# A change to a kernel

A Trainium2 kernel in Tile. Each change is traced through the code before it is run; then its result is given, and at the end why.

## The inputs

From the reference program:

~~~python
D_MODEL = 2048
BATCH = 1
SEQ = 256
DEPTH = 1
D_MIX = D_MODEL
RET_HEADS = 4
RET_DK = 256
RET_DV = 256
RET_CHUNK = 128
ROPE_BASE = 10000.0
NSA_HEADS = 8
NSA_KV_GROUPS = 2
NSA_HPG = NSA_HEADS // NSA_KV_GROUPS
NSA_DH = 128
CMP_LEN = 32
CMP_STRIDE = 16
SEL_LEN = 64
SEL_TOPK = 16
SEL_Q_BLOCK = 64
WIN = 512
WIN_Q_BLOCK = 128
N_BRANCH = 3
REL_BUCKETS = 32
REL_MAX_DIST = 128
D_FF = 5632
EPS = 1e-6
NEG = -1e30
FORCE = 1e4
RET_W = RET_HEADS * RET_DV
NSA_W = NSA_HEADS * NSA_DH
KV_W = NSA_KV_GROUPS * NSA_DH
IN_SPLITS = [RET_HEADS * RET_DK, RET_HEADS * RET_DK, RET_W, RET_W, NSA_W,
             KV_W, KV_W, KV_W, KV_W, KV_W, KV_W, NSA_HEADS * N_BRANCH]
D_IN = sum(IN_SPLITS)
kernel_name = "hymba_retnet_nsa_macaron_block"
_drawn_inputs = setup_inputs
def setup_inputs(seed: int = 0) -> dict:
    key = jax.random.key(seed)
    ks = jax.random.split(key, 24)
    f32 = jnp.float32
    def nrm(k, shape, scale):
        return jax.random.normal(k, shape, f32) * scale
    def gain(k, shape):
        return 1.0 + 0.05 * jax.random.normal(k, shape, f32)
    L, dh = CMP_LEN, NSA_DH
    return {
        "x": nrm(ks[0], (BATCH, SEQ, D_MODEL), 1.0),
        "ffn1_norm": gain(ks[1], (DEPTH, D_MODEL)),
        "ffn1_w1": nrm(ks[2], (DEPTH, D_MODEL, D_FF), D_MODEL ** -0.5),
        "ffn1_w3": nrm(ks[3], (DEPTH, D_MODEL, D_FF), D_MODEL ** -0.5),
        "ffn1_w2": nrm(ks[4], (DEPTH, D_FF, D_MODEL), D_FF ** -0.5),
        "mix_norm": gain(ks[5], (DEPTH, D_MODEL)),
        "w_in": nrm(ks[6], (DEPTH, D_MODEL, D_IN), D_MODEL ** -0.5),
        "ret_gn_gain": gain(ks[7], (DEPTH, RET_W)),
        "cmp_pe_k": nrm(ks[8], (DEPTH, L, dh), 0.1),
        "cmp_w1_k": nrm(ks[9], (DEPTH, L, dh, dh), (L * dh) ** -0.5),
        "cmp_w2_k": nrm(ks[10], (DEPTH, dh, dh), dh ** -0.5),
        "cmp_pe_v": nrm(ks[11], (DEPTH, L, dh), 0.1),
        "cmp_w1_v": nrm(ks[12], (DEPTH, L, dh, dh), (L * dh) ** -0.5),
        "cmp_w2_v": nrm(ks[13], (DEPTH, dh, dh), dh ** -0.5),
        "w_out": nrm(ks[14], (DEPTH, D_MIX, D_MODEL), D_MIX ** -0.5),
        "ffn2_norm": gain(ks[15], (DEPTH, D_MODEL)),
        "ffn2_w1": nrm(ks[16], (DEPTH, D_MODEL, D_FF), D_MODEL ** -0.5),
        "ffn2_w3": nrm(ks[17], (DEPTH, D_MODEL, D_FF), D_MODEL ** -0.5),
        "ffn2_w2": nrm(ks[18], (DEPTH, D_FF, D_MODEL), D_FF ** -0.5),
        "rel_bias": nrm(ks[19], (NSA_HEADS, REL_BUCKETS), 0.5),
        "final_norm": gain(ks[20], (D_MODEL,)),
    }
def setup_inputs(seed=0):
    import zlib
    import numpy as np
    out = dict(_drawn_inputs(seed))
    spreads = {}
    factors = {'ret_gn_gain': 3.027, 'cmp_pe_k': 31.297, 'cmp_pe_v': 3.189, 'ffn2_norm': 3.023}
    for name, (base, spread) in spreads.items():
        noise = np.random.default_rng([zlib.crc32(name.encode()), seed]).standard_normal(out[name].shape)
        drawn = base * np.exp(spread * noise) if base else spread * noise
        out[name] = __import__('jax').numpy.asarray(drawn.astype(out[name].dtype))
    for name, factor in factors.items():
        out[name] = (out[name] * factor).astype(out[name].dtype)
    return out
~~~

## The kernel

This version passes the check below.

~~~python
import numpy as np
import concourse.bass as bass
import concourse.tile as tile
from concourse import mybir
from concourse.masks import make_identity
F32 = mybir.dt.float32
F32R = mybir.dt.float32r
BF16 = mybir.dt.bfloat16
AF = mybir.ActivationFunctionType
ALU = mybir.AluOpType
AX = mybir.AxisListType
P = 128
D = 2048
S = 256
FF = 5632
KT = D // P
FB = FF // P
CH = 4
RH = 4
G = 2
HPG = 4
NCMP = 15
EPS = 1e-6
NEG = -1e30
WMAX = 1120
SCALE = 128 ** -0.5
WARM = 8
def _blocks_a(w, cols):
    n = len(cols)
    out = np.empty((n, 4, P, 4, 256), np.float32)
    for i, c in enumerate(cols):
        out[i] = w[:, c:c + 256].reshape(4, 4, P, 256).transpose(0, 2, 1, 3)
    return out.reshape(n * 4, P, 1024)
def _blocks_b(w, c0, rows=None):
    k = w.shape[0]
    return w[:, c0:c0 + 512].reshape(k // 256, 2, P, 512).transpose(0, 2, 1, 3).reshape(k // 256, P, 1024)
def _chunks(w):
    return np.concatenate([_blocks_b(w, 512 * c) for c in range(CH)])
def _layout(i):
    a = {}
    x = i["x"][0]
    a["x"] = np.ascontiguousarray(x)
    a["xt"] = np.ascontiguousarray(x.T.reshape(KT, P, S).transpose(1, 0, 2))
    for f in ("ffn1", "ffn2"):
        both = np.stack([i[f"{f}_{n}"][0].reshape(KT, P, FB, P) for n in ("w1", "w3")])
        first = both[:, :, :, :2].reshape(2, 8, 2, P, 2, P).transpose(1, 3, 2, 4, 0, 5).reshape(8, P, 1024)
        rest = both[:, :, :, 2:].reshape(2, CH, 4, P, FB - 2, P).transpose(4, 1, 3, 2, 0, 5).reshape(-1, P, 1024)
        a[f"{f}_w13"] = np.concatenate([first, rest])
        a[f"{f}_w2"] = _chunks(i[f"{f}_w2"][0])
    a["gains"] = np.ascontiguousarray(
        np.stack([i[n][0].reshape(KT, P).T for n in ("ffn1_norm", "mix_norm", "ffn2_norm")], axis=1))
    w = i["w_in"][0]
    cols = [5120, 5376, 5632, 6144] + [4096 + 256 * j for j in range(4)]
    for h in range(RH):
        cols += [256 * h, 1024 + 256 * h]
    a["win_a"] = _blocks_a(w, cols)
    vg = np.concatenate([w[:, 5888:6144], w[:, 6656:6680]], axis=1)
    a["win_vg"] = np.ascontiguousarray(vg.reshape(4, 4, P, 280).transpose(0, 2, 1, 3).reshape(4, P, 1120))
    a["win_vw"] = _blocks_a(w, [6400])
    a["win_b"] = np.concatenate([_blocks_b(w, c) for c in (2048, 2560, 3072, 3584)])
    wo = i["w_out"][0]
    a["wout"] = _chunks(np.concatenate([wo[1024:], wo[:1024]]))
    for n in "kv":
        a[f"cw1{n}"] = np.ascontiguousarray(
            i[f"cmp_w1_{n}"][0].reshape(2, 4, 4, P, P).transpose(1, 3, 2, 0, 4).reshape(4, P, 1024))
        a[f"cw2{n}"] = np.ascontiguousarray(i[f"cmp_w2_{n}"][0])
    a["pe"] = np.ascontiguousarray(np.stack([i["cmp_pe_k"][0].T, i["cmp_pe_v"][0].T], axis=1))
    a["gn"] = np.ascontiguousarray(i["ret_gn_gain"][0].reshape(8, P).T)
    a["fin"] = np.ascontiguousarray(i["final_norm"])
    a["relb"] = np.ascontiguousarray(np.tile(i["rel_bias"].T, (3, 1)))
    return a
def _bucket(n):
    n = np.maximum(n, 0)
    nf = np.maximum(n, 1).astype(np.float32)
    large = 16 + (np.log(nf / np.float32(16)) / np.float32(np.log(8.0)) * np.float32(16)).astype(np.int32)
    return np.where(n < 16, n, np.minimum(large, 31))
def _constants():
    import ml_dtypes
    c = {}
    half = 128
    inv = np.float32(10000.0) ** (-np.arange(half, dtype=np.float32) / np.float32(half))
    ang = np.arange(S, dtype=np.float32)[None, :] * inv[:, None].astype(np.float32)
    c["cs"] = np.stack([np.cos(ang), np.sin(ang)], axis=1).astype(np.float32)
    lg = np.log(1.0 - 2.0 ** (-5.0 - np.arange(RH)))
    d = np.arange(S)[None, :] - np.arange(P)[:, None]
    dec = np.where(d >= 0, np.exp(np.maximum(d, 0)[None] * lg[:, None, None]), 0.0) / 16.0
    c["dec"] = np.ascontiguousarray(dec.transpose(1, 0, 2)).astype(np.float32)
    r = np.arange(512) - 256
    oh = np.zeros((97, 512), np.float32)
    for part in range(3):
        oh[32 * part + _bucket(r), np.arange(512)] = (r >= 0)
    oh[96] = np.where(r < 0, NEG, 0.0)
    c["oh"] = np.stack([oh, oh[:, ::-1]], axis=1).astype(ml_dtypes.bfloat16)
    q = np.arange(P)[:, None]
    c["cmask"] = (q >= 16 * np.arange(16)[None, :] + 31).astype(np.float32)
    return c
class Weights:
    LOADS, SPLITS = 4, 2
    def __init__(self, nc, pool, specs):
        self.nc, self.pool, self.specs = nc, pool, specs
        self.raw, self.parts = {}, {}
        self.at = self.loaded = self.split = 0
        self.side = {}
    def pieces(self, j, n, parts):
        m = parts[j] if j < len(parts) else 1
        return [slice(n // m * i, n // m * (i + 1)) for i in range(m)]
    def load(self):
        ap, n = self.specs[self.loaded]
        t = self.pool.tile([P, WMAX], F32, tag="raw", bufs=self.LOADS, name="raw")
        for s in self.pieces(self.loaded, n, (2,)):
            self.nc.sync.dma_start(t[:, s], ap[:, s])
        self.raw[self.loaded] = t
        self.loaded += 1
    def divide(self, after=None):
        j = self.split
        while self.loaded <= j:
            self.load()
        _, n = self.specs[j]
        raw = self.raw.pop(j)
        hi = self.pool.tile([P, WMAX], F32R, tag="hi", bufs=3, name="hi")
        lo = self.pool.tile([P, WMAX], F32R, tag="lo", bufs=3, name="lo")
        for i, s in enumerate(self.pieces(j, n, (4, 4))):
            self.nc.scalar.copy(hi[:, s], raw[:, s])
            self.nc.vector.tensor_tensor(lo[:, s], raw[:, s], hi[:, s].bitcast(F32), op=ALU.subtract)
            if after:
                after(i)
        self.parts[j] = (hi, lo)
        self.split += 1
    def later(self, n, fn):
        self.side.setdefault(self.at + n, []).append(fn)
    def next(self):
        n = len(self.specs)
        while self.split < min(n, self.at + 1 + self.SPLITS):
            self.divide()
        while self.loaded < min(n, self.at + self.LOADS):
            self.load()
        for fn in self.side.pop(self.at, []):
            fn()
        got = self.parts.pop(self.at)
        self.at += 1
        return got
def program(tc, I, out):
    nc = tc.nc
    with (
        tc.tile_pool(name="keep", bufs=1) as keep,
        tc.tile_pool(name="wp", bufs=1) as wp,
        tc.tile_pool(name="st", bufs=2) as st,
        tc.tile_pool(name="ps", bufs=4, space=bass.MemoryType.PSUM) as pp,
        tc.tile_pool(name="dr", bufs=1, space=bass.MemoryType.DRAM) as dr,
    ):
        body(tc, nc, I, out, keep, wp, st, pp, dr)
def body(tc, nc, I, out, keep, wp, st, pp, dr):
    def ps(name):
        return pp.tile([P, 512], F32, tag="ps", name=name)
    def pm(name):
        return pp.tile([P, 512], F32, tag="pm", name=name)
    def tt(o, a, b, op):
        return nc.vector.tensor_tensor(o, a, b, op=op)
    specs = []
    def add(name, idx, n=1024):
        specs.append((I[name][idx], n))
    def add_pair(na, a, nb, b):
        for k in range(3):
            add(na, 4 * a + k)
        for k in range(3):
            add(nb, 4 * b + k)
        add(na, 4 * a + 3)
        add(nb, 4 * b + 3)
    def add_ffn(f):
        for t in range(FB * CH):
            add(f"{f}_w13", t)
        for t in range(CH * 22):
            add(f"{f}_w2", t)
    add_ffn("ffn1")
    add_pair("win_a", 0, "win_a", 1)
    for t in range(8, 16):
        add("win_a", t)
    for j, n in enumerate("kv"):
        for t in range(4):
            add("win_a", 16 + 4 * j + t)
            add(f"cw1{n}", t)
    for t in range(24, 32):
        add("win_a", t)
    for t in range(4):
        add("win_vg", t, 1120)
    for t in range(4):
        add("win_vw", t)
    for t in range(16):
        add("win_b", t)
    for h in range(RH):
        for t in range(8):
            add("win_a", 32 + 8 * h + t)
    for t in range(16, 32):
        add("win_b", t)
    for t in range(32):
        add("wout", t)
    add_ffn("ffn2")
    W = Weights(nc, wp, specs)
    xs = keep.tile([P, 2, D], F32, name="xs")
    ident = keep.tile([P, P], F32, name="ident")
    ones = keep.tile([P, P], F32, name="ones")
    gains = keep.tile([P, 3, KT], F32, name="gains")
    mhalf = keep.tile([P, 16], F32, name="mhalf")
    def xt_tile(x, c, name):
        x.append(keep.tile([P, 4, 2, S], F32R, tag=f"x{c}", name=f"{name}c{c}"))
    def split_x(xt, src, xg, gain, eng=nc.vector):
        eng.tensor_tensor(xg, src, gain[:, :, None].to_broadcast(list(xg.shape)), op=ALU.mult)
        nc.scalar.copy(xt[:, :, 0, :], xg)
        tt(xt[:, :, 1, :], xg, xt[:, :, 0, :].bitcast(F32), ALU.subtract)
    x1 = []
    for c in range(CH):
        xt_tile(x1, c, "x1")
    ss1 = st.tile([P, 2, CH], F32, name="ss1", bufs=1)
    def x1_pieces(j):
        return [slice(0, 1), slice(1, 2)] if j == 0 else [slice(0, 2)]
    def x1_load(landed, j, eng=nc.sync):
        for k in x1_pieces(j):
            eng.dma_start(landed[:, j, k, :], I["xt"][:, 2 * j + k.start:2 * j + k.stop, :])
    def x1_split(landed, j, ks=range(2)):
        for k in ks:
            c, kc = divmod(2 * j + k, 4)
            raw, gain = landed[:, j, k, :], gains[:, 0, 2 * j + k:2 * j + k + 1]
            hi, lo = x1[c][:, kc, 0, :], x1[c][:, kc, 1, :]
            nc.scalar.activation(hi, raw, AF.Copy, scale=gain)
            nc.vector.scalar_tensor_tensor(lo, raw, gain, hi.bitcast(F32), op0=ALU.mult, op1=ALU.subtract)
    nc.vector.memset(ones, 1.0)
    nc.vector.memset(mhalf, -0.5)
    warm = pm("warm")
    for k in range(WARM):
        nc.tensor.matmul(warm[:, :P], ones, ones, start=True, stop=True)
    def first_loads(fp):
        landed = fp.tile([P, KT, S], F32, tag="late", name="landed").rearrange("p (j k) s -> p j k s", k=2)
        nc.scalar.dma_start(gains, I["gains"])
        x1_load(landed, 0, nc.scalar)
        W.load()
        W.load()
        x1_load(landed, 1)
        W.load()
        x1_load(landed, 2)
        W.load()
        for j in range(3, 8):
            x1_load(landed, j)
        x1_split(landed, 0, [0])
        W.divide(lambda i: x1_split(landed, 0, [1]) if i == 1 else None)
        x1_split(landed, 1)
        W.divide()
        for j in range(2, 8):
            W.later(j - 2, lambda j=j: x1_split(landed, j))
        for k in range(2 * CH):
            c, t = divmod(k, 2)
            W.later(1 + k // 2, lambda c=c, t=t: nc.sync.dma_start(
                xs[:, t, 512 * c:512 * c + 512], I["x"][t * P:(t + 1) * P, 512 * c:512 * c + 512]))
            W.later(7 + k // 2, lambda c=c, t=t: sumsq(ss1, t, c))
    make_identity(nc, ident)
    def sumsq(ss, t, c):
        junk = st.tile([P, 512], F32, tag="junk", name="junk", bufs=1)
        nc.scalar.activation(junk, xs[:, t, 512 * c:512 * c + 512], AF.Square, accum_out=ss[:, t, c:c + 1])
    def rsqrt(o, v, n, mul, eng=nc.gpsimd):
        eng.tensor_scalar(o, v, mul, EPS, op0=ALU.mult, op1=ALU.add)
        nc.gpsimd.tensor_tensor(o, o, mhalf[:, :n], op=ALU.pow)
    def norm_start(ss, name):
        tot = st.tile([P, 2], F32, tag="tot", name=name + "t")
        nc.vector.tensor_reduce(tot, ss, axis=AX.X, op=ALU.add)
        rs = st.tile([P, 2], F32, tag="rs", name=name + "s")
        rsqrt(rs, tot, 2, 1.0 / D)
        dg = st.tile([P, 2, P], F32, tag="xg", name=name + "d", bufs=3)
        for t in range(2):
            nc.vector.tensor_scalar(dg[:, t, :], ident, rs[:, t:t + 1], None, op0=ALU.mult)
        return rs, dg
    def norm_row(dg, name):
        pr = ps(name + "p")
        nc.tensor.matmul(pr[:, :S], ones, dg.rearrange("p t s -> p (t s)"), start=True, stop=True)
        R = st.tile([P, S], F32, tag="R", name=name + "R", bufs=1)
        nc.vector.tensor_copy(R, pr[:, :S])
        return R
    def transpose_chunk(norm, x, c, t):
        pt = ps("pt")
        pt3 = pt.rearrange("p (j k) -> p j k", j=4)
        for j in range(4):
            nc.tensor.transpose(pt3[:, j, :], xs[:, t, 512 * c + P * j:512 * c + P * j + P], ident)
        xg = st.tile([P, 4, P], F32, tag="xg", name="xg", bufs=3)
        split_x(x[c][:, :, :, t * P:(t + 1) * P], pt3, xg, gains[:, norm, 4 * c:4 * c + 4])
    def tile_a(x, accs, c):
        hi, lo = (w[:, :1024].rearrange("p (k n) -> p k n", k=4) for w in W.next())
        for k in range(4):
            xk = x[c][:, k]
            for f, acc in enumerate(accs):
                cs = slice(f * P, (f + 1) * P)
                nc.tensor.matmul(acc, hi[:, k, cs], xk.rearrange("p j s -> p (j s)"), start=(c == 0 and k == 0),
                                 stop=False, skip_group_check=True)
                nc.tensor.matmul(acc[:, :S], lo[:, k, cs], xk[:, 0, :], start=False, stop=(c == 3 and k == 3),
                                 skip_group_check=True)
    def close_a(accs, dst):
        for f, acc in enumerate(accs):
            nc.scalar.copy(dst[:, f, :], acc[:, S:])
            tt(dst[:, f, :], acc[:, :S], dst[:, f, :], ALU.add)
    def block_a(x, dst, after=None):
        accs = pm("pa"), pm("pa")
        for c in range(CH):
            tile_a(x, accs, c)
            if after:
                after()
        close_a(accs, dst)
    def pair_a(x, da, db):
        aa, ab = [(pm("pa"), pm("pa")) for _ in range(2)]
        for accs, c in [(aa, 0), (aa, 1), (aa, 2), (ab, 0), (ab, 1), (ab, 2), (aa, 3), (ab, 3)]:
            tile_a(x, accs, c)
        close_a(aa, da)
        close_a(ab, db)
    def unit_b(lhs, ntiles, kper, width, last=None):
        acc = pm("p0"), pm("p1")
        held = 3 if last else 1
        def products(i, parts, t, cs=slice(0, width), o=None):
            hi, lo = (x[:, :kper * width].rearrange("p (k n) -> p k n", k=kper) for x in parts)
            for k in range(kper):
                a, b = lhs(i * kper + k, t)
                first = (i == 0 if o is None else i == ntiles - held) and k == 0
                end = i == ntiles - 1 and k == kper - 1
                to = acc[t][:, cs] if o is None else o
                check = dict(skip_group_check=bool(last))
                nc.tensor.matmul(to, a, hi[:, k, cs], start=first, stop=False, **check)
                nc.tensor.matmul(to, a, lo[:, k, cs], start=False, stop=False, **check)
                nc.tensor.matmul(to, b, hi[:, k, cs], start=False, stop=end, **check)
        for i in range(0, ntiles - held):
            parts = W.next()
            for t in range(2):
                products(i, parts, t)
        kept = []
        for j in range(held):
            kept.append(W.next())
            products(ntiles - held + j, kept[j], 0)
        if not last:
            products(ntiles - 1, kept[0], 1)
            return acc
        half = width // 2
        for j in range(held):
            products(ntiles - held + j, kept[j], 1, slice(0, half))
        last(acc)
        rest = pm("p2")[:, :half]
        for j in range(held):
            products(ntiles - held + j, kept[j], 1, slice(half, width), rest)
        return rest
    def lhs_x(x):
        def f(kt, t):
            c, k = divmod(kt, 4)
            return [x[c][:, k, j, t * P:(t + 1) * P] for j in range(2)]
        return f
    def up_tile(x, kt0, accs):
        nk = 8 // len(accs)
        hi, lo = (w[:, :1024].rearrange("p (k f n) -> p k f n", k=nk, n=P) for w in W.next())
        for k in range(nk):
            kt = kt0 + k
            xk = x[kt // 4][:, kt % 4]
            for f, acc in enumerate(accs):
                nc.tensor.matmul(acc, hi[:, k, f, :], xk.rearrange("p j s -> p (j s)"), start=(kt == 0), stop=False,
                                 skip_group_check=True)
                nc.tensor.matmul(acc[:, :S], lo[:, k, f, :], xk[:, 0, :], start=False, stop=(kt == KT - 1),
                                 skip_group_check=True)
    def ffn(x, get_row, row_at, finish, final=None, first=None):
        with tc.tile_pool(name="ff", bufs=1) as fp:
            hh = fp.tile([P, FB, S], F32R, name="hh")
            hl = [fp.tile([P, FB - KT, S], F32R, name="hl")]
            got = []
            if first:
                first(fp)
            def low(b):
                return hl[0][:, b, :] if b < FB - KT else hl[1][:, b - FB + KT, :]
            def gate(b, acc):
                r = fp.tile([P, 2, S], F32, tag="r", name="r", bufs=2)
                u = fp.tile([P, 2, S], F32, tag="u", name="u", bufs=2)
                for f in range(2):
                    nc.scalar.copy(r[:, f, :], acc[f][:, S:])
                    tt(u[:, f, :], acc[f][:, :S], r[:, f, :], ALU.add)
                def end():
                    tt(u, u, got[0][:, None, :].to_broadcast([P, 2, S]), ALU.mult)
                    nc.scalar.activation(r[:, 0, :], u[:, 0, :], AF.Silu)
                    tt(u[:, 1, :], u[:, 1, :], r[:, 0, :], ALU.mult)
                    nc.scalar.copy(hh[:, b, :], u[:, 1, :])
                    if b == FB - KT:
                        hl.append(fp.tile([P, KT, S], F32R, tag="late", name="hl1"))
                    tt(low(b), u[:, 1, :], hh[:, b, :].bitcast(F32), ALU.subtract)
                if got:
                    end()
                else:
                    W.later(row_at + b - 8, end)
            W.later(row_at, lambda: got.append(get_row()))
            accs = [pm("up") for _ in range(4)]
            for i in range(8):
                up_tile(x, 2 * i, accs)
            gate(0, accs[:2])
            gate(1, accs[2:])
            for b in range(2, FB):
                accs = pm("pu"), pm("pv")
                for c in range(CH):
                    up_tile(x, 4 * c, accs)
                gate(b, accs)
            def lhs_h(kt, t):
                return hh[:, kt, t * P:(t + 1) * P], low(kt)[:, t * P:(t + 1) * P]
            for c in range(CH):
                if final and c == CH - 1:
                    final(unit_b(lhs_h, 22, 2, 512, lambda p: finish(c, p)))
                else:
                    finish(c, unit_b(lhs_h, 22, 2, 512))
    rs = {}
    def first_row():
        rs[0] = norm_start(ss1, "n0")
        return norm_row(rs[0][1], "n0")
    def into(x, ss, norm, scale):
        def f(c, p):
            for t in range(2):
                xc = xs[:, t, 512 * c:512 * c + 512]
                if scale == 1.0:
                    tt(xc, xc, p[t], ALU.add)
                else:
                    nc.vector.scalar_tensor_tensor(xc, p[t], scale, xc, op0=ALU.mult, op1=ALU.add)
                sumsq(ss, t, c)
            if c == CH - 1:
                rs[norm] = norm_start(ss, f"n{norm}")
            for t in range(2):
                W.later(t + 1 + (c == CH - 1), lambda t=t: turn(c, t))
        def turn(c, t):
            if t == 0:
                xt_tile(x, c, f"x{norm + 1}")
            transpose_chunk(norm, x, c, t)
        return f
    oh = keep.tile([97, 2, 512], BF16, name="oh")
    relb = keep.tile([96, 8], F32, name="relb")
    rb = keep.tile([97, 8], BF16, name="rb")
    scr1 = dr.tile([8, 384], F32, name="scr1")
    scr = dr.tile([P, 8, 384], F32, name="scr")
    def bias_rows():
        part = [keep.tile([96, 8], BF16, name=f"part{j}") for j in range(3)]
        for j in range(3):
            nc.vector.tensor_copy(part[j], relb)
            nc.vector.tensor_copy(rb[32 * j:32 * j + 32, :], part[j][32 * j:32 * j + 32, :])
            if j < 2:
                tt(relb, relb, part[j], ALU.subtract)
        nc.vector.memset(rb[96:97, :], 1.0)
        vp = ps("vp")
        nc.tensor.matmul(vp[:8, :], rb, oh[:, 1, :], start=True, stop=True)
        vrow = st.tile([8, 512], F32, tag="junk", name="vrow", bufs=1)
        nc.vector.tensor_copy(vrow[:, :384], vp[:8, :384])
        nc.gpsimd.dma_start(scr1, vrow[:, :384])
    def bias_loads():
        nc.sync.dma_start(relb, I["relb"])
        nc.sync.dma_start(oh, I["oh"])
    W.later(40, bias_loads)
    W.later(60, bias_rows)
    W.later(80, lambda: nc.gpsimd.dma_start(scr, bass.AP(tensor=scr1.tensor, offset=scr1.offset,
                                                         ap=[[0, P], [384, 8], [1, 384]])))
    x2, x3 = [], []
    ss2 = st.tile([P, 2, CH], F32, tag="ss", name="ss2")
    ffn(x1, first_row, 11, into(x2, ss2, 1, 0.5), first=first_loads)
    ss3 = st.tile([P, 2, CH], F32, tag="ss", name="ss3")
    with tc.tile_pool(name="mx", bufs=1) as mp:
        mixer(nc, I, keep, mp, st, scr, oh, rb, ps, W, ident, x2, rs[1][0], lambda: norm_row(rs[1][1], "n1"),
              pair_a, block_a, unit_b, lhs_x(x2), rsqrt, into(x3, ss3, 2, 1.0))
    ss4 = st.tile([P, 2, CH + 2], F32, name="ss4", bufs=1)
    nc.vector.memset(ss4[:, 0, CH:CH + 1], 0.0)
    nc.vector.memset(ss4[:, :, CH + 1:], EPS)
    gb = []
    def finish(c, p):
        if not gb:
            gb.append(keep.tile([P, D], F32, tag="x0", name="gb"))
            nc.sync.dma_start(gb[0], I["fin"].partition_broadcast(P))
        gain = gb[0][:, 512 * c:512 * c + 512]
        for t in range(2):
            cs = slice(512 * c, 512 * c + 512)
            xc = xs[:, t, cs]
            nc.vector.scalar_tensor_tensor(xc, p[t], 0.5, xc, op0=ALU.mult, op1=ALU.add)
            if c < CH - 1:
                square(t, c, cs)
                tt(xc, xc, gain, ALU.mult)
            elif t == 0:
                square(t, c, cs)
                out_rows(t)
            else:
                square(t, c, slice(cs.start, cs.start + 256))
    def square(t, n, cs):
        junk = st.tile([P, 512], F32, tag="junk", name="junk", bufs=1)
        nc.scalar.activation(junk[:, :cs.stop - cs.start], xs[:, t, cs], AF.Square, scale=D ** -0.5,
                             accum_out=ss4[:, t, n:n + 1])
    def out_rows(t):
        tot = st.tile([P, 1], F32, tag="tot", name="n4t")
        nc.vector.tensor_reduce(tot, ss4[:, t, :], axis=AX.X, op=ALU.add)
        r4 = st.tile([P, 1], F32, tag="rs", name="n4s")
        nc.gpsimd.tensor_tensor(r4, tot, mhalf[:, :1], op=ALU.pow)
        xc = xs[:, t, D - 512:]
        tt(xc, xc, gb[0][:, D - 512:], ALU.mult)
        for k in range(CH):
            x = xs[:, t, 512 * k:512 * k + 512]
            if k % 2:
                nc.scalar.activation(x, x, AF.Copy, scale=r4)
            else:
                nc.vector.tensor_scalar(x, x, r4, None, op0=ALU.mult)
            nc.sync.dma_start(out[t * P:(t + 1) * P, 512 * k:512 * k + 512], x)
    def final(p):
        cs = slice(D - 256, D)
        xc = xs[:, 1, cs]
        nc.vector.scalar_tensor_tensor(xc, p, 0.5, xc, op0=ALU.mult, op1=ALU.add)
        square(1, CH, cs)
        out_rows(1)
    ffn(x3, lambda: norm_row(rs[2][1], "n2"), 5, finish, final)
def mixer(nc, I, keep, mp, st, scr, oh, rb, ps, W, ident, x2, rs, get_row, pair_a, block_a, unit_b, lhs, rsqrt, finish):
    later = W.later
    def tt(o, a, b, op):
        return nc.vector.tensor_tensor(o, a, b, op=op)
    def row(r, n):
        return r[:, None, :].to_broadcast([P, n, S])
    cs = mp.tile([P, 2, S], F32, name="cs")
    dec = mp.tile([P, RH, S], F32, name="dec")
    cmask = mp.tile([P, 16], F32, name="cmask")
    pe = mp.tile([P, 2, 32], F32, name="pe")
    gn = mp.tile([P, 8], F32, name="gn")
    w2 = [mp.tile([P, P], F32, name=f"w2{n}") for n in "kv"]
    for t, n in ((pe, "pe"), (cs, "cs"), (w2[0], "cw2k"), (w2[1], "cw2v"), (cmask, "cmask"), (dec, "dec"), (gn, "gn")):
        nc.gpsimd.dma_start(t, I[n])
    bias = mp.tile([P, 8, 272], F32, name="bias")
    bias0 = mp.tile([P, 8, 16], F32, name="bias0")
    diag = bass.AP(tensor=scr.tensor, offset=scr.offset + 127, ap=[[8 * 384 - 1, P], [384, 8], [1, S]])
    nc.gpsimd.dma_start(bias[:, :, 16:], diag)
    def bias_table():
        cp = ps("cp")
        cp4 = cp[:, :256].rearrange("p (t n h) -> p t n h", t=2, n=16)
        for t in range(2):
            for n in range(NCMP):
                c0 = 225 + P * t - 16 * n
                nc.tensor.matmul(cp4[:, t, n, :], oh[:, 0, c0:c0 + P], rb, start=True, stop=True)
        for t, dst in ((0, bias0), (1, bias)):
            nc.vector.memset(dst[:, :, NCMP:16], NEG)
            nc.vector.tensor_copy(dst[:, :, :NCMP], cp4[:, t, :NCMP, :].rearrange("p n h -> p h n"))
    kcat = mp.tile([P, G, 272], F32, name="kcat")
    kw = mp.tile([P, G, S], F32, name="kw")
    vcmp = mp.tile([P, G, P], F32R, name="vcmp")
    wcmp = mp.tile([P, 2, 2, 3, 16], F32R, name="wcmp")
    nq = mp.tile([P, 8, S], F32, tag="nq", name="nq")
    v0 = [mp.tile([P, 2, 256], F32R, name=f"{n}0") for n in ("vs", "vw")]
    v1 = [mp.tile([P, 256], F32, name=f"{n}1") for n in ("vs", "vw")]
    sg = mp.tile([P, 2, 24], F32, name="sg")
    yn = [mp.tile([P, 8, S], F32R, name=n) for n in ("ynh", "ynl")]
    ptc = mp.tile([P, 2, 2, P], F32R, name="ptc")
    nc.gpsimd.memset(vcmp.bitcast(F32), 0.0)
    nc.gpsimd.memset(ptc.bitcast(F32), 0.0)
    nc.gpsimd.memset(kcat[:, :, NCMP:16], 0.0)
    got = []
    later(5, lambda: got.append(get_row()))
    later(11, bias_table)
    kv = mp.tile([P, 2, G, S], F32, tag="t4", name="kv", bufs=3)
    pair_a(x2, kv[:, 0], kv[:, 1])
    R = got[0]
    both = mp.tile([P, 2, 16, 2, 34], F32R, tag="blk", name="blk")
    bh, bl = both[:, :, :, 0], both[:, :, :, 1]
    def blocks(b):
        tt(kv[:, b], kv[:, b], row(R, 2), ALU.mult)
        for src, cols in ((kv[:, b].rearrange("p g s -> p (g s)").rearrange("p (a l) -> p l a", l=16), slice(0, 32)),
                          (pe[:, b, :].rearrange("p (j l) -> p l j", l=16), slice(32, 34))):
            nc.scalar.copy(bh[:, b, :, cols], src)
            tt(bl[:, b, :, cols], src, bh[:, b, :, cols].bitcast(F32), ALU.subtract)
    blocks(0)
    later(2, lambda: blocks(1))
    later(4, lambda: tt(cs, cs, row(R, 2), ALU.mult))
    for dst in (kcat[:, :, 16:], kw):
        block_a(x2, dst)
        tt(dst, dst, row(R, 2), ALU.mult)
    hidT = mp.tile([P, 30], F32, name="hidT")
    hid3 = mp.tile([P, G, 3, 16], F32, name="hid3")
    nc.gpsimd.memset(hid3, 0.0)
    def compress_end(b, ph):
        half = mp.tile([68, 256], F32, tag="L0", name="half", bufs=2)
        nc.vector.tensor_copy(half, ph[:68, :256])
        def turn():
            pt = ps("pht")
            for j in range(2):
                nc.tensor.transpose(pt[:, 68 * j:68 * j + 68], half[:, P * j:P * j + P], ident[:68, :68])
            z = mp.tile([P, 2, 34], F32, tag="z", name="z")
            pt4 = pt[:, :136].rearrange("p (j q a) -> p j q a", j=2, q=2)
            nc.vector.tensor_copy(z, pt4[:, :, 1])
            tt(z, z, pt4[:, :, 0], ALU.add)
            tt(z[:, 0, 32:33], z[:, 0, 32:33], z[:, 1, 33:34], ALU.add)
            a, c = (z[:, j, :32].rearrange("p (g n) -> p g n", g=G) for j in range(2))
            tt(a[:, :, :NCMP], a[:, :, :NCMP], c[:, :, 1:], ALU.add)
            bias_z = z[:, 0, 32:33]
            if b == 0:
                nc.scalar.activation(hidT.rearrange("p (g n) -> p g n", g=G), a[:, :, :NCMP], AF.Silu, bias=bias_z)
            else:
                for k in range(3):
                    nc.scalar.activation(hid3[:, :, k, :NCMP], a[:, :, :NCMP], AF.Silu, bias=bias_z)
        def second():
            po = ps("pcmp")
            if b == 0:
                nc.tensor.matmul(po[:, :30], w2[0], hidT, start=True, stop=True)
                nc.vector.tensor_copy(kcat[:, :, :NCMP], po[:, :30].rearrange("p (g n) -> p g n", g=G))
            else:
                for g in range(G):
                    nc.tensor.matmul(po[:48, g * P:(g + 1) * P], hid3[:, g].rearrange("p k n -> p (k n)"), w2[1],
                                     start=True, stop=True)
                po3 = po[:, :256].rearrange("p (g e) -> p g e", g=G)
                nc.vector.tensor_copy(vcmp[:48], po3[:48])
                tt(vcmp[32:48], po3[32:48], vcmp[32:48].bitcast(F32), ALU.subtract)
        later(1, turn)
        later(3, second)
    ph = [ps("phk"), ps("phv")]
    turns = [(b, i) for b in range(2) for i in range(4)]
    def compress():
        b, i = turns.pop(0)
        hi, lo = (x[:, :1024].rearrange("p (l n) -> p l n", l=4) for x in W.next())
        o = ph[b][:68, :256]
        for l in range(4):
            l0 = 4 * i + l
            blk = both[:, b, l0].rearrange("p q a -> p (q a)")
            nc.tensor.matmul(o, blk, hi[:, l, :], start=(l0 == 0), stop=False)
            nc.tensor.matmul(o, blk, lo[:, l, :], start=False, stop=(l0 == 15))
        if i == 3:
            compress_end(b, ph[b])
    for j in range(4):
        q = nq[:, 2 * j:2 * j + 2, :]
        block_a(x2, q, compress if j < 2 else None)
        nc.vector.scalar_tensor_tensor(q, q, SCALE, row(R, 2), op0=ALU.mult, op1=ALU.mult)
    for j, width in ((0, 280), (1, 256)):
        p = unit_b(lhs, 4, 4, width)
        for t in range(2):
            dst = v1[j] if t else v0[j][:, 0, :]
            nc.vector.tensor_scalar(dst, p[t][:, :256], rs[:, t:t + 1], None, op0=ALU.mult)
            if t == 0:
                nc.vector.scalar_tensor_tensor(v0[j][:, 1, :], p[t][:, :256], rs[:, t:t + 1], dst.bitcast(F32),
                                               op0=ALU.mult, op1=ALU.subtract)
            if j == 0:
                nc.vector.tensor_scalar(sg[:, t, :], p[t][:, 256:280], rs[:, t:t + 1], None, op0=ALU.mult)
    nc.scalar.activation(sg, sg, AF.Exp, scale=-1.0)
    nc.vector.tensor_scalar(sg, sg, 1.0, None, op0=ALU.add)
    nc.vector.reciprocal(sg, sg)
    def attend(h):
        g = h // HPG
        L0 = mp.tile([P, 272], F32, tag="L0", name="L0", bufs=2)
        L1 = mp.tile([P, 528], F32, tag="L1", name="L1", bufs=2)
        mx = mp.tile([P, 2, 3], F32, tag="mx", name="mx", bufs=2)
        sm = mp.tile([P, 2, 3], F32, tag="sm", name="sm", bufs=2)
        cuts = ((L0, (0, 16, 144, 272)), (L1, (0, 16, 272, 528)))
        def scores0():
            p = ps("s0")
            q = nq[:, h, :P]
            nc.tensor.matmul(p[:, :144], q, kcat[:, g, :144], start=True, stop=True)
            nc.tensor.matmul(p[:, 144:272], q, kw[:, g, :P], start=True, stop=True)
            tt(L0[:, :16], p[:, :16], bias0[:, h, :], ALU.add)
            tt(L0[:, 16:].rearrange("p (b k) -> p b k", b=2), p[:, 16:272].rearrange("p (b k) -> p b k", b=2),
               bias[:, h, None, 144:].to_broadcast([P, 2, P]), ALU.add)
            soft(0)
        def scores1():
            p, p2 = ps("s1"), ps("s2")
            q = nq[:, h, P:]
            nc.tensor.matmul(p[:, :272], q, kcat[:, g, :], start=True, stop=True)
            nc.tensor.matmul(p2[:, :256], q, kw[:, g, :], start=True, stop=True)
            tt(L1[:, :272], p[:, :272], bias[:, h, :], ALU.add)
            tt(L1[:, 272:], p2[:, :256], bias[:, h, 16:], ALU.add)
            soft(1)
        def soft(t):
            L, cut = cuts[t]
            nc.vector.tensor_reduce(mx[:, t, 0:1], L[:, :16], axis=AX.X, op=ALU.max, negate=True)
            nc.vector.tensor_reduce(mx[:, t, 1:3], L[:, 16:].rearrange("p (b k) -> p b k", b=2), axis=AX.X,
                                    op=ALU.max, negate=True)
            for b in range(3):
                x = L[:, cut[b]:cut[b + 1]]
                nc.scalar.activation(x, x, AF.Exp, bias=mx[:, t, b:b + 1], accum_out=sm[:, t, b:b + 1])
        def weigh():
            nc.vector.reciprocal(sm, sm)
            tt(sm, sm, sg[:, :, 3 * h:3 * h + 3], ALU.mult)
            xc = mp.tile([P, 2, 16], F32, tag="z", name="xc")
            for t in range(2):
                L, cut = cuts[t]
                for b in range(3):
                    x = L[:, cut[b]:cut[b + 1]]
                    if t == 0 and b == 0:
                        nc.vector.scalar_tensor_tensor(xc[:, 0], x, sm[:, t, b:b + 1], cmask, op0=ALU.mult,
                                                       op1=ALU.mult)
                    elif b == 0:
                        nc.vector.tensor_scalar(xc[:, 1], x, sm[:, t, b:b + 1], None, op0=ALU.mult)
                    else:
                        nc.vector.tensor_scalar(x, x, sm[:, t, b:b + 1], None, op0=ALU.mult)
            wc = wcmp[:, h % 2]
            nc.scalar.copy(wc[:, :, 0::2, :], xc[:, :, None, :].to_broadcast([P, 2, 2, 16]))
            tt(wc[:, :, 1, :], xc, wc[:, :, 0, :].bitcast(F32), ALU.subtract)
        PT0 = mp.tile([P, 2, 2, S], F32R, tag="PT0", name="PT0", bufs=2)
        PT1 = mp.tile([P, 2, P], F32, tag="PT1", name="PT1", bufs=2)
        pc = ptc[:, h % 2]
        def turn():
            a, b = ps("ta"), ps("tb")
            for j, x in enumerate((L0[:, 16:144], L1[:, 16:144], L0[:, 144:], L1[:, 272:400])):
                nc.tensor.transpose(a[:, j * P:(j + 1) * P], x, ident)
            for j, x in enumerate((L1[:, 144:272], L1[:, 400:])):
                nc.tensor.transpose(b[:, j * P:(j + 1) * P], x, ident)
            for t in range(2):
                x = wcmp[:, h % 2, t].bitcast(F32).rearrange("p k n -> p (k n)")
                nc.tensor.transpose(b[:48, (2 + t) * P:(3 + t) * P], x, ident)
            a3 = a.rearrange("p (j q) -> p j q", j=2)
            nc.scalar.copy(PT0[:, 0], a3)
            tt(PT0[:, 1], a3, PT0[:, 0].bitcast(F32), ALU.subtract)
            nc.scalar.copy(PT1, b[:, :256].rearrange("p (j q) -> p j q", j=2))
            nc.vector.tensor_copy(pc[:48], b[:48, 256:].rearrange("p (j q) -> p j q", j=2))
        def values():
            o = ps("o")[:, :S]
            d = slice(g * P, (g + 1) * P)
            def mm(v, p, q0, start=False, stop=False):
                nc.tensor.matmul(o[:, q0:], v, p, start=start, stop=stop, skip_group_check=True)
            for j in range(2):
                for q, k in ((0, 0), (0, 1), (1, 0)):
                    mm(v0[j][:, q, d], PT0[:, k, j, :], 0, start=(j == q == k == 0))
            mm(vcmp[:, g, :], pc.rearrange("p j q -> p (j q)"), 0)
            mm(v1[0][:, d], PT1[:, 0, :], P)
            mm(v1[1][:, d], PT1[:, 1, :], P, stop=True)
            nc.scalar.copy(yn[0][:, h, :], o)
            tt(yn[1][:, h, :], o, yn[0][:, h, :].bitcast(F32), ALU.subtract)
        t0 = 2 + 6 * h
        later(t0, scores0)
        later(t0 + 1, scores1)
        later(t0 + 3, weigh)
        later(t0 + 5, turn)
        later(t0 + 7, values)
    for h in range(8):
        attend(h)
    vr = mp.tile([P, 2, 1024], F32, name="vr")
    for c in range(2):
        p = unit_b(lhs, 8, 2, 512)
        for t in range(2):
            nc.scalar.activation(vr[:, t, 512 * c:512 * c + 512], p[t], AF.Copy, scale=rs[:, t:t + 1])
    y = mp.tile([P, 2048], F32, tag="blk", name="y").rearrange("p (t e) -> p t e", t=2)
    def retain(h):
        qk = mp.tile([P, 2, 2, S], F32, tag="t4", name="qk", bufs=3)
        def rotate(i):
            p = qk[:, i]
            ab = mp.tile([P, 2, 2, S], F32, tag="t4", name="ab", bufs=3)
            tt(ab[:, 0], p, row(cs[:, 0], 2), ALU.mult)
            tt(ab[:, 1], p, row(cs[:, 1], 2), ALU.mult)
            tt(qk[:, i, 0], ab[:, 0, 0], ab[:, 1, 1], ALU.subtract)
            tt(qk[:, i, 1], ab[:, 0, 1], ab[:, 1, 0], ALU.add)
        sT = mp.tile([P, 384], F32, tag="sT", name="sT", bufs=2)
        def decay():
            p = ps("sT")
            for k in range(2):
                nc.tensor.matmul(p[:, :256], qk[:, 1, k, :P], qk[:, 0, k, :], start=(k == 0), stop=(k == 1))
            for k in range(2):
                nc.tensor.matmul(p[:, 256:384], qk[:, 1, k, P:], qk[:, 0, k, P:], start=(k == 0), stop=(k == 1))
            tt(sT[:, :256], p[:, :256], dec[:, h, :], ALU.mult)
            tt(sT[:, 256:], p[:, 256:384], dec[:, h, :P], ALU.mult)
        def values():
            p = ps("yr")
            e = slice(256 * h, 256 * h + 256)
            nc.tensor.matmul(p[:, :256], sT[:, :P], vr[:, 0, e], start=True, stop=True)
            nc.tensor.matmul(p[:, 256:], sT[:, P:256], vr[:, 0, e], start=True, stop=False)
            nc.tensor.matmul(p[:, 256:], sT[:, 256:], vr[:, 1, e], start=False, stop=True)
            mv = st.tile([P, 2, 2], F32, tag="mv", name="mv")
            for t in range(2):
                bn = st.tile([P, 6], F32, tag="bn", name="bn")
                nc.vector.bn_stats(bn, p[:, 256 * t:256 * t + 256])
                nc.vector.bn_aggr(mv[:, t, :], bn)
            r = st.tile([P, 2], F32, tag="gr", name="gr")
            rsqrt(r, mv[:, :, 1], 2, 1.0)
            for t in range(2):
                nc.vector.tensor_scalar(y[:, t, e], p[:, 256 * t:256 * t + 256], mv[:, t, 0:1], r[:, t:t + 1],
                                        op0=ALU.subtract, op1=ALU.mult)
        block_a(x2, qk[:, 0])
        rotate(0)
        block_a(x2, qk[:, 1])
        later(1, lambda: rotate(1))
        later(3, decay)
        later(5, values)
    for h in range(RH):
        retain(h)
    yr = []
    def gate(c, p):
        if c == 0:
            both = mp.tile([P, 2, 4, S], F32R, tag="nq", name="yr0")
        else:
            both = keep.tile([P, 2, 4, S], F32R, tag="x3", name="yr1")
        yr.append([both[:, 0], both[:, 1]])
        for t in range(2):
            s = mp.tile([P, 512], F32, tag="L1", name="gs", bufs=2)
            nc.scalar.activation(s, p[t], AF.Silu, scale=rs[:, t:t + 1])
            yc = y[:, t, 512 * c:512 * c + 512]
            tt(yc, yc, s, ALU.mult)
    def gate_turn(c, j0):
        pt = ps("yt")
        for j in range(2):
            for t in range(2):
                e = 512 * c + P * (j0 + j)
                nc.tensor.transpose(pt[:, S * j + P * t:S * j + P * t + P], y[:, t, e:e + P], ident)
        for j in range(2):
            gain = gn[:, 4 * c + j0 + j:4 * c + j0 + j + 1]
            src = pt[:, S * j:S * j + S]
            hi, lo = (x[:, j0 + j, :] for x in yr[c])
            nc.scalar.activation(hi, src, AF.Copy, scale=gain)
            nc.vector.scalar_tensor_tensor(lo, src, gain, hi.bitcast(F32), op0=ALU.mult, op1=ALU.subtract)
    for c in range(2):
        gate(c, unit_b(lhs, 8, 2, 512))
        later(1, lambda c=c: gate_turn(c, 0))
        later(2, lambda c=c: gate_turn(c, 2))
    def lhs_y(kt, t):
        ts = slice(t * P, (t + 1) * P)
        if kt < 8:
            return yn[0][:, kt, ts], yn[1][:, kt, ts]
        c, k = divmod(kt - 8, 4)
        return yr[c][0][:, k, ts], yr[c][1][:, k, ts]
    for c in range(CH):
        finish(c, unit_b(lhs_y, 8, 2, 512))
def kernel(**inputs):
    import concourse.bacc as bacc
    from concourse.bass_utils import run_bass_kernel_spmd
    arrays = {k: np.ascontiguousarray(v) for k, v in {**_layout(inputs), **_constants()}.items()}
    nc = bacc.Bacc("TRN2", target_bir_lowering=False, num_devices=1)
    I = {k: nc.dram_tensor(f"in_{k}", v.shape, mybir.dt.from_np(v.dtype), kind="ExternalInput").ap()
         for k, v in arrays.items()}
    out = nc.dram_tensor("out_y", (S, D), F32, kind="ExternalOutput").ap()
    with tile.TileContext(nc) as tc:
        program(tc, I, out)
    r = run_bass_kernel_spmd(nc, [{f"in_{k}": v for k, v in arrays.items()}], core_ids=[0])
    return np.asarray(r.results[0]["out_y"]).reshape(1, S, D)
~~~

## The check

Each version is built for the chip and then run in the instruction-level simulator with its race detector on. The run must end, and the outputs must be finite and agree with the reference within bounds. A version can fail by a data race, a semaphore race, a deadlock, NaN or inf, wrong values, a read of memory that it has not written, or a refusal by the build. The simulator fills memory that was never written with NaN and refuses most reads of bytes that still belong to an earlier tile. Tile gives a tile its slot at its first write; tiles of one tag take their slots in the order in which the code first writes them, while other ready work may be reordered; a deadlock over slots is found when the kernel is built.

## Change 1, to the kernel above

~~~diff
--- before.py
+++ after.py
@@ -1,3 +1,4 @@
+from contextlib import ExitStack, contextmanager
 import numpy as np
 import concourse.bass as bass
 import concourse.tile as tile
@@ -47,8 +48,8 @@
         rest = both[:, :, :, 2:].reshape(2, CH, 4, P, FB - 2, P).transpose(4, 1, 3, 2, 0, 5).reshape(-1, P, 1024)
         a[f"{f}_w13"] = np.concatenate([first, rest])
         a[f"{f}_w2"] = _chunks(i[f"{f}_w2"][0])
-    a["gains"] = np.ascontiguousarray(
-        np.stack([i[n][0].reshape(KT, P).T for n in ("ffn1_norm", "mix_norm", "ffn2_norm")], axis=1))
+    gains = np.stack([i[n][0].reshape(KT, P).T for n in ("ffn1_norm", "mix_norm", "ffn2_norm")], axis=1)
+    a["x0"] = np.concatenate([gains.reshape(P, 3 * KT), a["xt"][:, 0, :]], axis=1)
     w = i["w_in"][0]
     cols = [5120, 5376, 5632, 6144] + [4096 + 256 * j for j in range(4)]
     for h in range(RH):
@@ -96,19 +97,26 @@
     return c
 class Weights:
     LOADS, SPLITS = 4, 2
-    def __init__(self, nc, pool, specs):
-        self.nc, self.pool, self.specs = nc, pool, specs
+    def __init__(self, tc, nc, pool, specs):
+        self.tc, self.nc, self.pool, self.specs = tc, nc, pool, specs
+        self.last = []
         self.raw, self.parts = {}, {}
         self.at = self.loaded = self.split = 0
         self.side = {}
     def pieces(self, j, n, parts):
         m = parts[j] if j < len(parts) else 1
         return [slice(n // m * i, n // m * (i + 1)) for i in range(m)]
-    def load(self):
+    @contextmanager
+    def behind(self):
+        with ExitStack() as stack:
+            for i in self.last:
+                stack.enter_context(self.tc.issue_after(i.ins))
+            yield
+    def load(self, first=None):
         ap, n = self.specs[self.loaded]
         t = self.pool.tile([P, WMAX], F32, tag="raw", bufs=self.LOADS, name="raw")
-        for s in self.pieces(self.loaded, n, (2,)):
-            self.nc.sync.dma_start(t[:, s], ap[:, s])
+        for i, s in enumerate(self.pieces(self.loaded, n, (2, 2))):
+            (first if first and i == 0 else self.nc.sync).dma_start(t[:, s], ap[:, s])
         self.raw[self.loaded] = t
         self.loaded += 1
     def divide(self, after=None):
@@ -120,8 +128,10 @@
         hi = self.pool.tile([P, WMAX], F32R, tag="hi", bufs=3, name="hi")
         lo = self.pool.tile([P, WMAX], F32R, tag="lo", bufs=3, name="lo")
         for i, s in enumerate(self.pieces(j, n, (4, 4))):
-            self.nc.scalar.copy(hi[:, s], raw[:, s])
-            self.nc.vector.tensor_tensor(lo[:, s], raw[:, s], hi[:, s].bitcast(F32), op=ALU.subtract)
+            with self.behind():
+                a = self.nc.scalar.copy(hi[:, s], raw[:, s])
+                b = self.nc.vector.tensor_tensor(lo[:, s], raw[:, s], hi[:, s].bitcast(F32), op=ALU.subtract)
+            self.last = [a, b]
             if after:
                 after(i)
         self.parts[j] = (hi, lo)
@@ -195,11 +205,12 @@
     for t in range(32):
         add("wout", t)
     add_ffn("ffn2")
-    W = Weights(nc, wp, specs)
+    W = Weights(tc, nc, wp, specs)
     xs = keep.tile([P, 2, D], F32, name="xs")
     ident = keep.tile([P, P], F32, name="ident")
     ones = keep.tile([P, P], F32, name="ones")
-    gains = keep.tile([P, 3, KT], F32, name="gains")
+    x0 = keep.tile([P, 3 * KT + S], F32, name="x0")
+    gains = x0[:, :3 * KT].rearrange("p (n k) -> p n k", n=3)
     mhalf = keep.tile([P, 16], F32, name="mhalf")
     def xt_tile(x, c, name):
         x.append(keep.tile([P, 4, 2, S], F32R, tag=f"x{c}", name=f"{name}c{c}"))
@@ -211,18 +222,19 @@
     for c in range(CH):
         xt_tile(x1, c, "x1")
     ss1 = st.tile([P, 2, CH], F32, name="ss1", bufs=1)
-    def x1_pieces(j):
-        return [slice(0, 1), slice(1, 2)] if j == 0 else [slice(0, 2)]
-    def x1_load(landed, j, eng=nc.sync):
-        for k in x1_pieces(j):
-            eng.dma_start(landed[:, j, k, :], I["xt"][:, 2 * j + k.start:2 * j + k.stop, :])
+    def x1_load(landed, j, ks=slice(0, 2)):
+        nc.sync.dma_start(landed[:, j, ks, :], I["xt"][:, 2 * j + ks.start:2 * j + ks.stop, :])
     def x1_split(landed, j, ks=range(2)):
         for k in ks:
             c, kc = divmod(2 * j + k, 4)
             raw, gain = landed[:, j, k, :], gains[:, 0, 2 * j + k:2 * j + k + 1]
+            if j == k == 0:
+                raw = x0[:, 3 * KT:]
             hi, lo = x1[c][:, kc, 0, :], x1[c][:, kc, 1, :]
-            nc.scalar.activation(hi, raw, AF.Copy, scale=gain)
-            nc.vector.scalar_tensor_tensor(lo, raw, gain, hi.bitcast(F32), op0=ALU.mult, op1=ALU.subtract)
+            with W.behind():
+                a = nc.scalar.activation(hi, raw, AF.Copy, scale=gain)
+                b = nc.vector.scalar_tensor_tensor(lo, raw, gain, hi.bitcast(F32), op0=ALU.mult, op1=ALU.subtract)
+            W.last = [a, b]
     nc.vector.memset(ones, 1.0)
     nc.vector.memset(mhalf, -0.5)
     warm = pm("warm")
@@ -230,31 +242,34 @@
         nc.tensor.matmul(warm[:, :P], ones, ones, start=True, stop=True)
     def first_loads(fp):
         landed = fp.tile([P, KT, S], F32, tag="late", name="landed").rearrange("p (j k) s -> p j k s", k=2)
-        nc.scalar.dma_start(gains, I["gains"])
-        x1_load(landed, 0, nc.scalar)
-        W.load()
-        W.load()
+        nc.sync.dma_start(x0, I["x0"])
+        x1_load(landed, 0, slice(1, 2))
+        W.load(nc.scalar)
         x1_load(landed, 1)
         W.load()
         x1_load(landed, 2)
         W.load()
-        for j in range(3, 8):
-            x1_load(landed, j)
+        x1_load(landed, 3)
+        W.load()
+        x1_load(landed, 4)
         x1_split(landed, 0, [0])
         W.divide(lambda i: x1_split(landed, 0, [1]) if i == 1 else None)
         x1_split(landed, 1)
         W.divide()
+        for j in range(5, 8):
+            W.later(j - 4, lambda j=j: x1_load(landed, j))
         for j in range(2, 8):
             W.later(j - 2, lambda j=j: x1_split(landed, j))
         for k in range(2 * CH):
             c, t = divmod(k, 2)
-            W.later(1 + k // 2, lambda c=c, t=t: nc.sync.dma_start(
+            W.later(2 + k // 2, lambda c=c, t=t: nc.sync.dma_start(
                 xs[:, t, 512 * c:512 * c + 512], I["x"][t * P:(t + 1) * P, 512 * c:512 * c + 512]))
-            W.later(7 + k // 2, lambda c=c, t=t: sumsq(ss1, t, c))
+            W.later(6 + k // 2, lambda c=c, t=t: sumsq(ss1, t, c))
     make_identity(nc, ident)
     def sumsq(ss, t, c):
         junk = st.tile([P, 512], F32, tag="junk", name="junk", bufs=1)
-        nc.scalar.activation(junk, xs[:, t, 512 * c:512 * c + 512], AF.Square, accum_out=ss[:, t, c:c + 1])
+        with W.behind():
+            nc.scalar.activation(junk, xs[:, t, 512 * c:512 * c + 512], AF.Square, accum_out=ss[:, t, c:c + 1])
     def rsqrt(o, v, n, mul, eng=nc.gpsimd):
         eng.tensor_scalar(o, v, mul, EPS, op0=ALU.mult, op1=ALU.add)
         nc.gpsimd.tensor_tensor(o, o, mhalf[:, :n], op=ALU.pow)
~~~

### Trace

1. Hunks in order.
- Imports: `ExitStack, contextmanager`.
- `_layout`: `a["gains"]` goes. `a["x0"]` is gains reshaped to [128, 48] joined with `a["xt"][:, 0, :]` [128, 256], so [128, 304].
- `Weights.__init__` takes `tc`; adds `last` and `behind()`, which opens `tc.issue_after(i.ins)` for each kept instruction.
- `load(first=None)`: pieces `(2, 2)`, so tiles 0 and 1 arrive as two DMAs; the first may go on another queue. Tag `raw`, 4 slots.
- `divide`: copy and subtract run under `behind()`; `self.last = [a, b]`. Tags `hi`, `lo`, 3 slots.
- `body`: `Weights(tc, ...)`; the `gains` tile is replaced by `x0 = keep.tile([P, 3 * KT + S], F32, name="x0")` and a view `gains`. Pool `keep`, bufs=1.
- `x1_load`/`x1_split`: `ks` slices; the (0,0) piece reads `x0[:, 3 * KT:]`; `behind()` is added.
- `first_loads`: new DMA order; loads j=5..7 are deferred; xs loads move to trips 2..5, sums to 6..9.
- `sumsq`: under `behind()`.

2. Layout of `x0`. The stack has shape (128, 3, 16); the reshape puts norm n, tile k at column 16n + k. The view `"p (n k) -> p n k", n=3` reads the same column. Columns 48..303 hold kt=0 of `xt`, which is what `landed[:, 0, 0, :]` held. DMA shapes match at [128, 304]. No remaining line reads `I["gains"]`. Contents are right.

3. Is anything of `landed` read unwritten? `x1_load(landed, 0, slice(1, 2))` writes j=0, k=1 only, and the split of j=k=0 replaces `raw` with the `x0` slice, so the hole is not read. Loads 1..4 are issued in `first_loads`; `W.later(j - 4, ...)` puts 5, 6, 7 at trips 1, 2, 3, while splits sit at `j - 2` = 3, 4, 5. `up_tile` trip i needs kt 2i and 2i+1, split at trip i-2 (j=0 and 1 up front). Last: j=7 is loaded at 3, split at 5, used at 7. Writers are traced before readers.

4. xs and ss1. The k=0 load is at trip 2, its sum at 6; the k=7 load is at 5, its sum at 9. `first_row` sits at 11, so all eight `ss1` columns are written before `norm_start` reads them.

5. Weight slots. `first_loads` calls `W.load` four times, for tiles 0..3, equal to LOADS. At trip 0, `next` divides tile 2 and loads nothing more. At trip 1, tile 3 is divided and then load 4 takes the slot of raw 0, whose readers are already traced. Hi/lo tile 3 takes the slot of tile 0, whose matmuls were traced in trip 0. A middle trip such as 100 divides 102 into the slot of 99. At the last trips `min(n, ...)` stops both loops. The split DMAs cover columns 0..511 and 512..1023, disjoint halves.

6. Can the `behind()` edges form a cycle by themselves? Each edge runs from an instruction traced earlier to a later one on the same engine. `W.last` starts empty; the callback at `i == 1` sets it to the x1 split, and the next piece follows that. `sumsq` only follows. All edges point forward in trace order, so a cycle would need a slot wait pointing backward.

7. Is there such a backward slot wait? The new tile is `x0 = keep.tile([P, 3 * KT + S], F32, name="x0")`, with no tag. A tile without a tag takes its variable name as default tag. The kernel's own `w2 = [mp.tile([P, P], F32, name=f"w2{n}") for n in "kv"]`, two tiles live together in a bufs=1 pool, suggests that `name` decides where one is given. Here variable and name are both `x0`, so either reading gives tag `x0`. Meanwhile `xt_tile` makes `keep.tile([P, 4, 2, S], F32R, tag=f"x{c}", ...)`, and for c=0 that is tag `x0` in the same pool. `tc.tile_pool(name="keep", bufs=1)` gives the tag one slot. The old name `gains` met no other tag.

8. Following the slot. `nc.sync.dma_start(x0, I["x0"])` is the first write of tag `x0` and takes the only slot. Next, `x1_split(landed, 0, [0])` runs `nc.scalar.activation(hi, raw, AF.Copy, scale=gain)` with `hi = x1[0][:, 0, 0, :]`, the first write of tile x1c0 under the same tag. It needs the slot, which is free only once every accessor of the `x0` tile is done. That same activation reads the `x0` tile, both as `raw` and as `gain`, so it would wait for itself.

9. Could the tile be released before that? Later accessors remain: the other `x1_split` calls, and `split_x` through `gains[:, norm, 4 * c:4 * c + 4]` for norms 1 and 2, at the end of ffn1 and of the mixer. The `split_x` reads for norms 1 and 2 need x1 complete. No second slot exists, and sharing a tag sizes the slot to the larger tile rather than adding one. The wait cannot be met on any schedule.

10. Remaining places. Scalar and sync may both start DMAs, and the two half-tile writes of raw 0 are disjoint, with the copies dependent on both. `AF.Copy` with a [128, 1] `scale` view of `x0` is legal in SBUF, as before. `i.ins` depends on what the instruction builders return, which is not printed.

11. Weighing. Data layout, load timing and ordering edges close. The shared tag `x0` in a one-slot pool makes the first write of x1c0 wait for the release of a tile that the same instruction reads. This would be met at scheduling, before any simulated value. The remaining doubt is whether a default tag shares a namespace with an explicit one. The forecast is a deadlock over slots found at build.

Verdict before the run: it deadlocks (chance of passing: 8 in 100).

### Result

The version deadlocked.

~~~text
DeadlockException: Deadlock detected!
Tile x1c0_74 (needed by I-122, InstActivation from kernel.py::235) is waiting for a slot of tag 'x0' of pool 'keep' (bufs=1); all of that tag's slots are held by x0_72.
Tile raw_182 (needed by I-183, InstDMACopy from kernel.py::119) is waiting for a slot of tag 'raw' (without tag= or offset=, a tile's tag is its name) of pool 'wp' (bufs=4); all of that tag's slots are held by raw_108, raw_112, raw_116, raw_119.
If the tiles on a line above must be live at the same time, raise bufs= for their tag or give some of them another tag.
  line 827, in kernel: with tile.TileContext(nc) as tc:
~~~

## Trying a fix

Steps 7 to 9 found this. The message's x1c0_74 is the first chunk from `xt_tile`, I-122 its first write, and x0_72 the new landing tile that holds the only `x0` slot. The `raw_182` line, with four slots held, is likely the stall behind it. The landing tile needs its own tag.

~~~diff
--- before.py
+++ after.py
@@ -210,5 +210,5 @@
     ident = keep.tile([P, P], F32, name="ident")
     ones = keep.tile([P, P], F32, name="ones")
-    x0 = keep.tile([P, 3 * KT + S], F32, name="x0")
+    x0 = keep.tile([P, 3 * KT + S], F32, tag="gx", name="x0")
     gains = x0[:, :3 * KT].rearrange("p (n k) -> p n k", n=3)
     mhalf = keep.tile([P, 16], F32, name="mhalf")
~~~

Tag `gx` is printed nowhere else, so x1c0 no longer waits for the tile that it reads. The tile of 304 floats now has its own 1216 bytes per partition, against 192 for the old `gains`. The risk is the space total, with `hh`, `hl`, `late` and the weight tiles live together, and then an ordering edge or the raw slots behind the first fault. Chance of passing: 83 in 100.

The patched version was refused by the build.

~~~text
ValueError: Not enough space for pool "mx" with 103.0625 kb per partition, max_allocated=0 in MemoryType.SB. There was 102.21875 kb per partition left
  Pool allocated at kernel.py:470
  line 828, in kernel: program(tc, I, out)
  line 155, in program: tc.tile_pool(name="keep", bufs=1) as keep,
~~~

### A second try, on top of the first

The patch for the first cause fell short. Its own tag `gx` costs 304 * 4 = 1216 bytes per partition in `keep`, where `gains` took 16 * 3 * 4 = 192. That is 1024 bytes more, kept through the mixer. Pool `mx` needs 103.0625 kb and 102.21875 are left, so 864 bytes are missing; with the small `gains` tile 103.21875 would be left. Only the 48 gains must outlive the start, so the landing tile must not live in `keep`. Tag `xg` of `st` already has three slots of 512 floats and is idle until `norm_start` at trip 11. The landing tile goes there, `x1_split` reads it directly, and one copy saves the gains for norms 1 and 2. A new tag in `st` would cost space again.

~~~diff
--- before.py
+++ after.py
@@ -210,6 +210,6 @@
     ident = keep.tile([P, P], F32, name="ident")
     ones = keep.tile([P, P], F32, name="ones")
-    x0 = keep.tile([P, 3 * KT + S], F32, tag="gx", name="x0")
-    gains = x0[:, :3 * KT].rearrange("p (n k) -> p n k", n=3)
+    x0 = st.tile([P, 3 * KT + S], F32, tag="xg", name="x0", bufs=3)
+    gains = keep.tile([P, 3, KT], F32, name="gains")
     mhalf = keep.tile([P, 16], F32, name="mhalf")
     def xt_tile(x, c, name):
@@ -228,5 +228,5 @@
         for k in ks:
             c, kc = divmod(2 * j + k, 4)
-            raw, gain = landed[:, j, k, :], gains[:, 0, 2 * j + k:2 * j + k + 1]
+            raw, gain = landed[:, j, k, :], x0[:, 2 * j + k:2 * j + k + 1]
             if j == k == 0:
                 raw = x0[:, 3 * KT:]
@@ -257,4 +257,5 @@
         x1_split(landed, 1)
         W.divide()
+        nc.vector.tensor_copy(gains, x0[:, :3 * KT].rearrange("p (n k) -> p n k", n=3))
         for j in range(5, 8):
             W.later(j - 4, lambda j=j: x1_load(landed, j))
~~~

`keep` returns to its old size, which leaves 103.21875 kb for a pool of 103.0625, and tag `xg` grows nowhere. The landing tile's last reader is the split of j=7 at trip 5, before the tag is used again. The copied gains are read only by `split_x`, traced later. The remaining risk lies in the issue order that `behind` adds and in the values, since no run has reached the simulator yet. Chance of passing: 87 in 100.

The patched version passed the check.

The run confirms both repairs together: slots, space, order and values passed, in the simulator and not on a chip. Nothing is over-ordered, and the joined load and the `behind` edges stay, for one added copy. "The landing tile needs its own tag" is false: it passed sharing `xg`. "must not live in `keep`" is too strong, since `oh` there has 2048 bytes and is unused until trip 40. "Only the 48 gains must outlive the start" counts 16 too many: `split_x` reads only the 32 gains of norms 1 and 2, and the 16 of norm 0 are read from the landing tile, for the last time at trip 5.

## Why change 1 failed

The rule that decides the first fault is that a tile without `tag=` or `offset=` takes its name as tag, in the same namespace as explicit tags; the message states it. Before the change the tile was named `gains`, which met no tag in `keep`.

The second rule is of space: tiles that share a tag share its bytes, and a new tag adds its own. The collision had hidden the cost of the landing tile inside the 8192 bytes of the c=0 tile, so pool `mx` fitted in the first run. The old `gains` tile had left room for `mx`, with 160 bytes to spare.

On a chip. The build stops while the instructions are being ordered, so no program exists and nothing reaches a chip.

The trace in hindsight. Steps 7 to 9 decided it and hold. Recounted: 48 + 256 = 304 columns, four raw loads against four slots, x1 loads at trips 1, 2, 3 with splits at 3, 4, 5, sums at 6 to 9 before trip 11.

The doubt left in step 11, whether a default tag shares a namespace with an explicit one, is settled by the message's own words. Step 10's doubt about `i.ins` is settled too: the patched version keeps `behind()`. Step 5 followed the `raw` slots in trace order and so did not list the second stalled tile, which likely follows from the first. No step counted space, which became a fault only once the tile had a tag of its own.

To carry over. When a change adds or renames an untagged tile in a pool, compare its name with every tag in that pool, those given with f-strings expanded and those that other untagged tiles take from their names; if more tiles of one tag must be live at the same time than the tag has slots, the build deadlocks, and with `bufs=1` two are enough. Before giving it a tag of its own, count the bytes that the tag adds against the space that later pools need.
